# A change to a kernel

A Trainium2 kernel in raw Bass. Each change is traced through the code before it is run; then its result is given, and at the end why.

## The inputs

From the reference program:

~~~python
D_MODEL = 1024
BATCH = 1
SEQ = 256
DEPTH = 2
GRID_W = 64
CTX_LEN = 256
N_MIXERS = 3
NORM_EPS = 1e-6
CHUNK = 64
GLA_HEADS = 4
GLA_KEY = D_MODEL // 2
GLA_VAL = D_MODEL
GLA_DK = GLA_KEY // GLA_HEADS
GLA_DV = GLA_VAL // GLA_HEADS
GLA_RANK = 16
GLA_GATE_NORM = 16.0
GLA_IN = 2 * GLA_KEY + 2 * GLA_VAL + 2 * GLA_RANK
RW_HEAD = 64
RW_HEADS = D_MODEL // RW_HEAD
RW_DECAY_LORA = 64
RW_A_LORA = 64
RW_G_LORA = 160
RW_GN_EPS = 64e-5
MB_INNER = 2 * D_MODEL
MB_HEADDIM = 64
MB_HEADS = MB_INNER // MB_HEADDIM
MB_GROUPS = 4
MB_HPG = MB_HEADS // MB_GROUPS
MB_STATE = 128
MB_BC = MB_GROUPS * MB_STATE
MB_CONV_W = 5
MB_CONV_CH = MB_INNER + 2 * MB_BC
MB_IN = 2 * MB_INNER + 2 * MB_BC + 2 * MB_HEADS
D_FF = 2816
N_EXPERTS = 8
TOP_K = 2
D_FF_EXPERT = 3584
N_GLA = len(range(0, DEPTH, N_MIXERS))
N_RWKV = len(range(1, DEPTH, N_MIXERS))
N_MAMBA = len(range(2, DEPTH, N_MIXERS))
N_DENSE = len(range(0, DEPTH, 2))
N_MOE = len(range(1, DEPTH, 2))
~~~

The reference program's inputs, by name, type and shape:

~~~text
x: float32 [1, 256, 1024]
c: float32 [1, 1024]
ctx: float32 [1, 256, 1024]
c_ctx: float32 [1024]
mod_w: float32 [2, 1024, 6144]
mod_b: float32 [2, 6144]
norm_g: float32 [2, 4, 1024]
gla_w_in: float32 [1, 1024, 3104]
gla_w_g2: float32 [1, 2, 16, 512]
gla_b_g: float32 [1, 2, 512]
gla_norm_g: float32 [1, 256]
gla_w_out: float32 [1, 1024, 1024]
rw_mu: float32 [1, 6, 1024]
rw_w_rkv: float32 [1, 3, 1024, 1024]
rw_w_o: float32 [1, 1024, 1024]
rw_w0: float32 [1, 2, 1024]
rw_w1: float32 [1, 2, 1024, 64]
rw_w2: float32 [1, 2, 64, 1024]
rw_a0: float32 [1, 2, 1024]
rw_a1: float32 [1, 2, 1024, 64]
rw_a2: float32 [1, 2, 64, 1024]
rw_g1: float32 [1, 1024, 160]
rw_g2: float32 [1, 160, 1024]
rw_k_k: float32 [1, 1024]
rw_k_a: float32 [1, 1024]
rw_r_k: float32 [1, 16, 64]
rw_ln_g: float32 [1, 1024]
rw_ln_b: float32 [1, 1024]
mb_w_in: float32 [0, 1024, 5184]
mb_conv_w: float32 [0, 5, 3072]
mb_conv_b: float32 [0, 3072]
mb_dt_bias: float32 [0, 2, 32]
mb_a_log: float32 [0, 2, 32]
mb_d: float32 [0, 32]
mb_norm_g: float32 [0, 2048]
mb_w_out: float32 [0, 2048, 1024]
ff_w_gu: float32 [1, 1024, 5632]
ff_w_d: float32 [1, 2816, 1024]
moe_router: float32 [1, 1024, 8]
moe_w_gu: float32 [1, 8, 1024, 7168]
moe_w_d: float32 [1, 8, 3584, 1024]
~~~

## The kernel

This version passes the check below. Parts that the changes do not touch are left out, as marked.

~~~python
import concourse.bass as bass
from concourse import mybir
from contextlib import ExitStack
import numpy as np
F32 = mybir.dt.float32
ALU = mybir.AluOpType
ACT = mybir.ActivationFunctionType
AX = mybir.AxisListType
P = 128
D = 1024
KT = D // P
SEG = 256
TOK = 2 * SEG
CH = 64
NCH = TOK // CH
EPS = 1e-6
GH, GDK, GDV, GRANK = 4, 128, 256, 16
GKEY, GVAL = GH * GDK, GH * GDV
DFF = 2816
FT = DFF // P
RING = 6
SLOT = 2048
PACKS = [[("mod_b", 96), ("c", 8), ("c_ctx", 8), ("gla_b_g", 8), ("gla_norm_g", 2)],
         [("norm_g", 64), ("rw_mu", 48), ("rw_w0", 16)],
         [("rw_a0", 16), ("rw_k_k", 8), ("rw_k_a", 8), ("rw_r_k", 8), ("rw_ln_g", 8), ("rw_ln_b", 8)]]
VEC = {}
# ... lines 27 to 31 left out
HP = D // P
SC = SEG // CH
GW = 64
GRK = 160
DECAY = float(np.exp(-0.5))
N_MASKS = 2 * (5 + 6 * 2 * 2)
NE, FE = 8, 3584
CAP = 112
PARTS = -(-SEG // CAP)
MORE_ITEMS = (PARTS - 1) * NE
GCOLS = 896
GT_N = GCOLS // P
GROUPS = FE // GCOLS
GU_UNITS, GU_RING, GU_SLOT = 2 * GROUPS * 4, 8, 2 * GCOLS
WD_UNITS, WD_RING, WD_SLOT = FE // SEG, 7, 2 * D
assert GU_UNITS % GU_RING == 0 and WD_UNITS % WD_RING == 0
def hybrid_backbone(nc, A, out):
    ctx = ExitStack()
    with ctx:
        def sb(name, cols):
            return ctx.enter_context(nc.sbuf_tensor(name, [P, cols], F32))
        def sem(name):
            return ctx.enter_context(nc.semaphore(name))
        X = sb("x_stream", KT * TOK)[:, :].rearrange("p (k t) -> p k t", k=KT)
        ARENA = 32000
# ... lines 57 to 65 left out
        masks2 = sb("masks2", 2 * P)
# ... lines 67 to 71 left out
        banks = ctx.enter_context(nc.psum_tensor("banks", [P, 8 * 512], F32))
        ps = [banks[:, 512 * i:512 * i + 512] for i in range(8)]
        def at(off, *dims):
            n = 1
            for d in dims:
                n *= d
            assert off + n <= ARENA, (off, n)
            v = arena[:, off:off + n]
            if len(dims) == 2:
                return v.rearrange("p (a b) -> p a b", a=dims[0])
            if len(dims) == 3:
                return v.rearrange("p (a b c) -> p a b c", a=dims[0], b=dims[1])
            return v
        x_tm = at(0, 4, D)
        packs = at(4096, 3, P)
        H = at(0, KT, TOK)
        Y1 = at(0, KT, TOK)
        Q = at(4096, GH, TOK)
        K = at(6144, GH, TOK)
        V = at(8192, 4, GVAL)
        O1 = at(8192, KT, TOK)
        R = at(12288, KT, TOK)
        GL = at(16384, TOK)
        LA = at(16896, GH, TOK)
        E = at(18944, GH, TOK)
        QF = at(20992, GH, TOK)
        KF = at(23040, GH, TOK)
        KDT = [at(25088 + 2048 * d, 4, GKEY) for d in range(2)]
        DEC = [at(29184 + 32 * d, GH, NCH) for d in range(2)]
        W2 = at(29248, 2, GKEY)
        ATT = at(18944, 2, TOK)
        ATB = at(19968, TOK)
        ST = at(20480, 2, GDV)
        KC = at(29248, GH, TOK)
        QD, KI = [QF, Q], [KF, K]
# ... lines 107 to 109 left out
        HID = at(4096, FT, TOK)
        SIL = at(15360, 4, TOK)
        O2 = at(17408, KT, TOK)
        KK, KEY = at(0, SC, HP, CH), at(2048, SC, HP, CH)
        AA = [at(4096 + 2048 * d, SC, HP, CH) for d in range(2)]
        SG = [at(8192 + 2048 * d, SC, HP, CH) for d in range(2)]
        VT = at(12288, SC, HP, CH)
        RR = at(14336, SC, HP, CH)
        YY = at(16384, SC, HP, CH)
        XX = at(16384, KT, SEG)
        HS = at(18432, KT, SEG)
        XJ = [at(20480 + 2048 * n, KT, SEG) for n in range(2)]
        WL, AL = at(24576, SEG), at(24832, SEG)
# ... lines 123 to 126 left out
        LM = [[at(30720 + 64 * (2 * m + q), CH) for q in range(2)] for m in range(6)]
        STRICT = [at(30720 + 64 * (12 + q), CH) for q in range(2)]
        INCL = [at(30720 + 64 * (14 + q), CH) for q in range(2)]
        EYE2 = at(30720 + 64 * 16, CH)
        HEAD_ONES = at(31808, P)
        PC = [at(31936 + 8 * d, HP) for d in range(2)]
        KAM = at(31952, HP)
        def halves(v):
            return [v[:, 512 * n:512 * n + 512].rearrange("p (a b) -> p a b", a=HP) for n in range(2)]
        twins = [arena[:, 18432 + 1024 * n:18432 + 1024 * n + 1024] for n in range(11)]
        twins += [ring[:, 1024 * n:1024 * n + 1024] for n in range(RING * SLOT // 1024)] + [sq[:, :], ntmp[:, :]]
        WORK = []
        BLOCK_DIAGONAL = ("B", "K", "T", "NT", "A_bd", "Lak", "NTl", "TT", "X")
# ... lines 140 to 158 left out
        HTM = at(4096, 2, D)
        XG = at(6144, KT, CAP)
        HX = at(7040, FE // P, CAP)
        SX = at(10176, GT_N, CAP)
        YS = at(10960, D)
        PG = at(11984, 2, CAP)
        PW = at(12208, 2, CAP)
        PWT = at(12432, SEG)
        YA = at(12688, KT, SEG)
        RT = at(14736, KT, NE)
        LOG, SEL, EXL, RK0 = (at(14800 + 16 * n, 2, NE) for n in range(4))
        CMB, RK = (at(14864 + 16 * PARTS * n, 2, PARTS * NE) for n in range(2))
        GT, EQ = at(14960, 2, NE, NE), at(15088, 2, NE, NE)
        TRI = at(15216, NE, NE)
        SLOTS = at(15280, P)
        BEFORE = at(15408, P)
        MX = at(15536, 2)
        OT = at(15600, 2, D)
        OVER, BELOW, COUNT = (masks2[:, 16 * n:16 * n + MORE_ITEMS] for n in range(3))
        EXPERT = masks2[:, 48:48 + MORE_ITEMS].bitcast(mybir.dt.int32)
        more_i = masks2[:, 64:64 + 2 * MORE_ITEMS + 1].bitcast(mybir.dt.int32)
        gu_slots = [ring_arena[:, GU_SLOT * i:GU_SLOT * i + GU_SLOT] for i in range(GU_RING)]
        wd_slots = [arena[:, 17664 + WD_SLOT * i:17664 + WD_SLOT * i + WD_SLOT] for i in range(WD_RING)]
        S = {n: sem(n) for n in (
            "x_in vec_in small_in consts zeroed "
            "ff_mm x_t x_t_out vec_t vec_out csil csil_zero mod_mm mod_copy mod_sel mod_add mod_out "
            "sq_ready sq_used std_ready nt_ready h_ready post_done "
            "pj pj_out gla_prep_v gla_prep_s kd_t kd_t_out "
# ... lines 187 to 189 left out
            "st_zero off_zero u_ready b_mm b_out mean_mm mean_sub var_sq var_mm var_std yn gate_mm o_in "
            "h_tm h_tm_out rt_in logits ex_in ex_out sel pos route pg xg xg_out sil hh pwt pwt_out yd_out sc sc_out gu_used wd_used "
            "v_chain s_chain p_chain out_t out_c stored").split()}
        def mod(layer, j, k, sg):
            c = 96 * layer + 2 * (8 * j + k) + (1 - sg)
            return mods[:, c:c + 1]
        def pre_gain(layer, sub, k, sg):
            c = (layer * 4 + 2 * sub) * 16 + 2 * k + (1 - sg)
            return gain[:, c:c + 1]
        def post_gain(layer, sub, k, sg):
            c = (layer * 4 + 2 * sub + 1) * 16 + 2 * k + (1 - sg)
            return gain[:, c:c + 1]
        def second_items(eng, item):
            eng.wait_ge(S["route"], 1)
            with eng.Fori(0, MORE_ITEMS) as x:
                over = eng.value_load(more_i[0:1, bass.ds(x, 1)], min_val=0, max_val=1)
                n = eng.value_load(more_i[0:1, bass.ds(x + MORE_ITEMS, 1)], min_val=NE, max_val=NE + MORE_ITEMS)
                with eng.If(over > 0):
                    item(x, n)
            return eng.value_load(more_i[0:1, 2 * MORE_ITEMS:2 * MORE_ITEMS + 1], min_val=NE, max_val=NE + MORE_ITEMS)
        def two_banks(b):
            return banks[:, 512 * b:512 * b + 1024].rearrange("p (a b) -> p a b", a=HP)
        def by_chunk(bank):
            return bank[:, 0:SEG].rearrange("p (c t) -> p c t", c=SC)
        def tok_cols(sg):
            return slice(SEG * sg, SEG * sg + SEG)
# ... lines 216 to 223 left out
        N_SMALL = 2
        def cols256(w, n, width=256):
            v = w.rearrange("(k p) n -> p k n", p=P)
            return [v[:, :, i * 256:i * 256 + width] for i in range(n)]
        chunks, frees, first = [], [], {}
        def stream(name, views, said, start, step):
            first[name] = len(chunks)
            for i, v in enumerate(views):
                chunks.append(v)
                frees.append((S[said], start + step * (i + 1)))
        def mod_rounds(layer, r):
            w = A["mod_w"][layer]
            return [w[k * P:(k + 1) * P, 2048 * r:2048 * r + 2048].rearrange("(o p) n -> p o n", o=1) for k in range(KT)]
# ... lines 237 to 256 left out
        PROJ_END = [49 + 50, 49 + 50 + 60]
        KEY_PJ = [p + 34 for p in PJ1]
        MIX_DONE = [PJ1[sg] + n for sg, ns in enumerate(((1, 18, 42, 50), (1, 18, 42, 50, 58, 60))) for n in ns]
# ... lines 260 to 264 left out
        PE_STEPS, DV_STEPS, AC_STEPS = [], [], []
# ... lines 266 to 276 left out
            def __init__(self, steps, sems):
                self.steps, self.sems = steps, sems
            def value(self, lat, i, name):
                n = len(self.steps[lat])
                return SC * len(self.steps[0]) * lat + i * n + self.steps[lat].index(name) + 1
            def before(self, lat, i):
                return SC * len(self.steps[0]) * lat + i * len(self.steps[lat])
        PES, DVS, ACS = Steps(PE_STEPS, pe_s), Steps(DV_STEPS, dv_s), Steps(AC_STEPS, ac_s)
        all_scanned = SC * (len(PE_STEPS[0]) + len(PE_STEPS[1]))
        def slot(cid, k):
            v = ring[:, (cid % RING) * SLOT:(cid % RING + 1) * SLOT]
            return v.rearrange("p (k n) -> p k n", k=k)
        def arrived(eng, cid):
            eng.wait_ge(w_in[cid % RING], 16 * (cid // RING + 1))
        block = ctx.enter_context(nc.Block())
        @block.sync
        def _(sp):
# ... lines 294 to 323 left out
            def expert(e, n):
# ... lines 325 to 332 left out
                for u in range(WD_UNITS):
                    src = wd[e, SEG * u:SEG * u + SEG, :].rearrange("(k p) n -> p k n", p=P)
                    sp.wait_ge(S["wd_used"], WD_UNITS * n + u + 1)
                    sp.dma_start(wd_slots[u % WD_RING].rearrange("p (k n) -> p k n", k=2), src).then_inc(wd_in[u % WD_RING], 16)
            with sp.Fori(0, NE) as e:
                expert(e, e)
            def more(x, n):
                e = sp.value_load(EXPERT[0:1, bass.ds(x, 1)], min_val=0, max_val=NE - 1)
                expert(e, n)
# ... lines 342 to 346 left out
        def _(pool):
            g = nc.gpsimd
            n = [0]
            def link(ins):
                n[0] += 1
                ins.then_inc(S["p_chain"], 1)
                pool.wait_ge(S["p_chain"], n[0])
# ... lines 354 to 377 left out
                def select(v, op, base, mult, pattern):
                    g.affine_select(out=v[rows], in_=v[rows], compare_op=op, fill=0.0, base=base,
                                    pattern=pattern, channel_multiplier=mult).then_inc(S["masks1"], 1)
                    count[0] += 1
                    pool.wait_ge(S["masks1"], count[0])
# ... lines 383 to 424 left out
            pool.dma_start(GW2B[0:GRK - P, :], A["rw_g2"][0, P:GRK, :]).then_inc(S["rw_small"], 16)
            pool.wait_ge(S["post_done"], 3 * KT)
            pool.dma_start(RT[:, :, :], A["moe_router"][0].rearrange("(k p) n -> p k n", p=P)).then_inc(S["rt_in"], 16)
            link(g.memset(TRI[:, :, :], 1.0))
            link(g.memset(BEFORE[:, :], 1.0))
            link(g.memset(YA[:, :, :], 0.0))
            link(g.memset(YS[0:CAP, :], 0.0))
            link(g.memset(PWT[0:CAP, :], 0.0))
            g.affine_select(out=TRI[:, :, :], in_=TRI[:, :, :], compare_op=ALU.is_gt, fill=0.0, base=0,
                            pattern=[[1, NE], [-1, NE]], channel_multiplier=0).then_inc(S["consts"], 1)
            g.affine_select(out=BEFORE[:, :], in_=BEFORE[:, :], compare_op=ALU.is_gt, fill=0.0, base=0,
                            pattern=[[1, P]], channel_multiplier=-1).then_inc(S["consts"], 1)
            g.iota(SLOTS[:, :], pattern=[[1, P]], base=0, channel_multiplier=0, allow_small_or_imprecise_dtypes=True).then_inc(S["consts"], 1)
            pool.wait_ge(S["o_in"], HP)
            pool.wait_ge(S["b_mm"], HP)
            g.iota(EXPERT, pattern=[[0, PARTS - 1], [1, NE]], base=0, channel_multiplier=0).then_inc(S["consts"], 1)
        @block.tensor
        def _(pe):
            T = nc.tensor
            def norm_stats(n, width):
                for k in range(KT):
                    pe.wait_ge(S["sq_ready"], KT * n + k + 1)
                    T.matmul(ps[7][:, 0:width], ones[:, :], sq[:, (k % 2) * TOK:(k % 2) * TOK + width],
                             start=(k == 0), stop=(k == KT - 1)).then_inc(S["sq_used"], 1)
# ... lines 449 to 460 left out
            def mod_step(r, k, bank):
                arrived(pe, first[f"mod{r}"] + k)
                w = slot(first[f"mod{r}"] + k, 4)
                for j in range(4):
                    ins = T.matmul(bank[32 * j:32 * j + 32, :], csil[r // 3][:, k, :], w[:, j, :],
                                   start=(k == 0), stop=(k == KT - 1))
                ins.then_inc(S["mod_mm"], 1)
            def mod_select(r, bank):
                pe.wait_ge(S["mod_copy"], r + 1)
                pick = ident[:, :].rearrange("p (j b) -> p j b", b=32)[:, :, 0:2]
                for c in range(4):
                    ins = T.matmul(bank[:, 0:32].rearrange("p (j c s) -> p j c s", j=4, c=4)[:, :, c, :],
                                   mod_rows[r][:, c * P:c * P + P], pick, start=True, stop=True)
                ins.then_inc(S["mod_sel"], 1)
# ... lines 475 to 483 left out
            def next_bank():
                n = tile[0]
                tile[0] += 1
                if n >= 6:
                    pe.wait_ge(S["pj_out"], n - 5)
                return ps[n % 6]
            def project(cid, src, width, n_chunks):
                for i in range(n_chunks):
                    arrived(pe, cid + i)
                    w = slot(cid + i, KT)
                    for j in range(2):
                        b = next_bank()
                        for k in range(KT):
                            ins = T.matmul(b[:, 0:width], w[:, k, j * P:j * P + P], src[:, k, :],
                                           start=(k == 0), stop=(k == KT - 1))
                        ins.then_inc(S["pj"], 1)
# ... lines 500 to 512 left out
            def gate_tiles(d):
                for h in range(GH):
                    T.matmul(next_bank()[:, :], W2[0:32, d, h * P:h * P + P], GL[0:32, :],
                             start=True, stop=True).then_inc(S["pj"], 1)
            def keys_by_token(d):
                pe.wait_ge(S["gla_prep_v"], 5 * d + 5)
                for t in range(4):
                    n = 4 * d + t
                    if n >= 2:
                        pe.wait_ge(S["kd_t_out"], n - 1)
                    for h in range(GH):
                        ins = T.transpose(ps[6 + n % 2][:, h * P:h * P + P], E[:, h, t * P:t * P + P], ident[:, :])
                    ins.then_inc(S["kd_t"], 1)
# ... lines 526 to 549 left out
            for h in range(GH):
# ... lines 551 to 564 left out
                for i in range(NCH):
                    for d in range(2):
                        if i < NCH - 1:
# ... lines 568 to 572 left out
                            T.matmul(ps[4 + d + 2 * (n % 2)][:, 0:GDV],
                                     KDT[d][r0:r0 + CH, c // 2, h * P:h * P + P],
                                     V[r0:r0 + CH, c // 2, h * GDV:h * GDV + GDV],
                                     start=True, stop=True).then_inc(S["sup"], 1)
                    if i >= 1:
                        for d in range(2):
# ... lines 579 to 637 left out
            def mix(sg):
                pe.wait_ge(S["mix_ready"], jn[0] + 1)
                jn[0] += 1
                return XJ[(jn[0] - 1) % 2]
            def hidden(w, cols, src):
                b = next_bank()
                for k in range(KT):
                    ins = T.matmul(b[0:cols, 0:SEG], w[:, k, :], src[:, k, :], start=(k == 0), stop=(k == KT - 1))
                ins.then_inc(S["pj"], 1)
            def segment(sg):
                norm_stats(4 + sg, SEG)
                pe.wait_ge(S["rw_small"], 16 * 7 * (sg + 1))
                for w1, w2, hid in ((LW1, LW2, WL), (LA1, LA2, AL)):
                    hidden(w1, P, mix(sg))
                    pe.wait_ge(S["pj_out"], tile[0])
                    for d in range(2):
                        for p in range(HP):
                            T.matmul(next_bank()[:, 0:SEG], w2[CH * d:CH * d + CH, p * P:p * P + P],
                                     hid[CH * d:CH * d + CH, :], start=True, stop=True).then_inc(S["pj"], 1)
                project(first[f"rw_k{sg}"], mix(sg), SEG, 4)
                for p in range(HP):
# ... lines 659 to 661 left out
                    T.matmul(ps[6 + p % 2][:, 0:SEG], HEAD_ONES[:, :], sq[:, (p % 2) * TOK:(p % 2) * TOK + SEG],
                             start=True, stop=True).then_inc(S["kn_mm"], 1)
                project(first[f"rw_v{sg}"], mix(sg), SEG, 4)
                if sg:
# ... lines 666 to 674 left out
                def heads(d, name, b, terms, need):
                    for c, n in need:
                        pe.wait_ge(c.sems[d], c.value(lat, i, n))
                    for p in range(HP):
                        for q, (lhs, rhs) in enumerate(terms):
                            for r in rows:
                                ins = T.matmul(bank[d][b][r, p * CH:p * CH + CH], lhs[r, p, :], rhs[r, p, :],
                                               start=(q == 0), stop=(q == len(terms) - 1))
                    ins.then_inc(pe_s[d], 1)
                def pairs(d, name, out, terms, need):
                    for c, n in need:
                        pe.wait_ge(c.sems[d], c.value(lat, i, n))
                    for p in range(HP):
                        for q, (lhs, rhs) in enumerate(terms):
                            if rhs is None:
                                ins = T.transpose(out[:, p, :], lhs[:, p, :], ident[:, :])
                            else:
                                ins = T.matmul(out[:, p, :], lhs[:, p, :], rhs[:, p, :],
                                               start=(q == 0), stop=(q == len(terms) - 1))
                    ins.then_inc(pe_s[d], 1)
                def bk(d, b):
                    return bank[d][b].rearrange("p (a b) -> p a b", a=HP)
                def bk2(d, b):
                    return two_banks(4 * d + b)
# ... lines 699 to 745 left out
            for p in range(HP):
                pe.wait_ge(S["u_ready"], p + 1)
                if p >= 2:
                    pe.wait_ge(S["b_out"], p - 1)
                T.matmul(by_chunk(ps[p % 2]), HEAD_ONES[:, :], U1[:, :, p, :], start=True, stop=True).then_inc(S["b_mm"], 1)
            for p in range(HP):
                if p >= 2:
                    pe.wait_ge(S["mean_sub"], p - 1)
                T.matmul(by_chunk(ps[2 + p % 2]), HEAD_ONES[:, :], YY[:, :, p, :], start=True, stop=True).then_inc(S["mean_mm"], 1)
            pe.wait_ge(S["rw_small"], 16 * 16)
            for p in range(HP):
# ... lines 757 to 759 left out
                T.matmul(ps[4 + p % 2][:, 0:SEG], HEAD_ONES[:, :], sq[:, (p % 2) * TOK:(p % 2) * TOK + SEG],
                         start=True, stop=True).then_inc(S["var_mm"], 1)
                if p >= 2:
                    pe.wait_ge(S["o_in"], p - 1)
                T.matmul(ps[6 + p % 2][:, 0:SEG], GW2A[:, p * P:p * P + P], G1[:, :], start=True, stop=False)
                T.matmul(ps[6 + p % 2][:, 0:SEG], GW2B[0:GRK - P, p * P:p * P + P], G2, start=False,
                         stop=True).then_inc(S["gate_mm"], 1)
            pe.wait_ge(S["o_in"], HP)
            for i in range(4):
# ... lines 769 to 779 left out
            norm_stats(7, SEG)
            T.transpose(ps[5][:, 0:P], ident[:, :], ident[:, :]).then_inc(S["wd_used"], WD_RING)
            pe.wait_ge(S["h_ready"], 5 * KT)
            pe.wait_ge(S["consts"], 10)
# ... lines 784 to 794 left out
            pe.wait_ge(S["sel"], 1)
            T.matmul(ps[5][:, 0:NE], BEFORE[:, :], SEL[:, 0, :], start=True, stop=True)
            T.matmul(ps[5][:, NE:2 * NE], ones[:, :], SEL[:, 0, :], start=True, stop=False)
            T.matmul(ps[5][:, NE:2 * NE], BEFORE[:, :], SEL[:, 1, :], start=False, stop=True)
            for t in range(2):
                ins = T.matmul(ps[5][:, 2 * NE:3 * NE], ones[:, :], SEL[:, t, :], start=(t == 0), stop=(t == 1))
            ins.then_inc(S["pos"], 1)
            pe.wait_ge(S["h_tm_out"], 4)
            pe.wait_ge(S["route"], 1)
            def scatter(n, q):
                if q < 2:
                    pe.wait_ge(S["yd_out"], 2 * n)
                    pe.wait_ge(S["pwt_out"], n)
                else:
                    pe.wait_ge(S["sc_out"], 4 * n + q - 1)
                for k in (2 * q, 2 * q + 1):
                    ins = T.matmul(ps[4 + q % 2][:, (k % 2) * SEG:(k % 2) * SEG + SEG], YS[0:CAP, k * P:k * P + P],
                                   PWT[0:CAP, :], start=True, stop=True)
                ins.then_inc(S["sc"], 1)
            def item(n):
                pe.wait_ge(S["pg"], 4 * n + 4)
                pe.wait_ge(S["pwt_out"], n)
                pe.wait_ge(S["sc_out"], 4 * n)
                for q in range(2):
                    for k in range(4 * q, 4 * q + 4):
                        for t in range(2):
                            ins = T.matmul(ps[4 + q][:, (k % 4) * CAP:(k % 4) * CAP + CAP], HTM[:, t, k * P:k * P + P],
                                           PG[:, t, :], start=(t == 0), stop=(t == 1))
                    ins.then_inc(S["xg"], 1)
                for g in range(GROUPS):
                    for half in range(2):
                        pe.wait_ge(S["sil" if half == 0 else "hh"], 2 * GROUPS * n + 2 * g)
                        for kp in range(4):
                            u = 8 * g + 4 * half + kp
                            pe.wait_ge(gu_in[u % GU_RING], 16 * (u // GU_RING + 1) + 16 * (GU_UNITS // GU_RING) * n)
                            if g == 0 and half == 0 and kp % 2 == 0:
                                pe.wait_ge(S["xg_out"], 2 * n + kp // 2 + 1)
                            w = gu_slots[u % GU_RING].rearrange("p (k n) -> p k n", k=2)
                            for c, kk in [(c, kk) for c in range(GT_N) for kk in range(2)]:
                                bank = ps[2 * half + c // 4]
                                for h in range(2):
                                    ins = T.matmul(bank[CH * h:CH * h + CH, (c % 4) * CAP:(c % 4) * CAP + CAP],
                                                   w[:, kk, c * P + CH * h:c * P + CH * h + CH], XG[:, 2 * kp + kk, :],
                                                   start=(kp == 0 and kk == 0 and c % 4 == 0), stop=(kp == 3 and kk == 1),
                                                   skip_group_check=True)
                            ins.then_inc(S["gu_used"], 1)
                    scatter(n, g)
                pe.wait_ge(S["sc_out"], 4 * n + 3)
                for t in range(2):
                    ins = T.transpose(ps[4][0:CAP, t * P:t * P + P], PW[:, t, :], ident[:, :])
                ins.then_inc(S["pwt"], 1)
                for u in range(WD_UNITS):
                    pe.wait_ge(wd_in[u % WD_RING], 16 * (u // WD_RING + 1) + 16 * (WD_UNITS // WD_RING) * n)
                    pe.wait_ge(S["hh"], 2 * GROUPS * n + 2 * ((2 * u + 1) // GT_N) + 2)
                    w = wd_slots[u % WD_RING].rearrange("p (k n) -> p k n", k=2)
                    for k in range(2):
                        for h in range(2):
                            ins = T.matmul(ps[6 + h][0:CAP, :], HX[:, 2 * u + k, :], w[:, k, 512 * h:512 * h + 512],
                                           start=(u == 0 and k == 0), stop=(u == WD_UNITS - 1 and k == 1))
                    ins.then_inc(S["wd_used"], 1)
            with pe.Fori(0, NE) as e:
                item(e)
            items = second_items(pe, lambda x, n: item(n))
            pe.wait_ge(S["sc_out"], 4 * items)
            for q in range(4):
                scatter(items, q)
            pe.wait_ge(S["sc_out"], 4 * items + 4)
            norm_stats(8, SEG)
            pe.wait_ge(S["post_done"], 4 * KT)
            for t in range(2):
                for q in range(2):
                    for k in range(4 * q, 4 * q + 4):
# ... lines 867 to 870 left out
        def _(act):
            C = nc.scalar
            n_link = [0]
            def link(ins):
                n_link[0] += 1
                ins.then_inc(S["s_chain"], 1)
                act.wait_ge(S["s_chain"], n_link[0])
            def norm_stats(n, src, width):
                for k in range(KT):
                    if KT * n + k >= 2:
                        act.wait_ge(S["sq_used"], KT * n + k - 1)
                    C.activation(sq[:, (k % 2) * TOK:(k % 2) * TOK + width], src[:, k, :], ACT.Square).then_inc(S["sq_ready"], 1)
                act.wait_ge(S["sq_used"], KT * n + KT)
                C.activation(std[:, 0:width], ps[7][:, 0:width], ACT.Sqrt, scale=1.0 / D, bias=EPS).then_inc(S["std_ready"], 1)
            def modulate(m, dst, layer, sub, segs):
                for k in range(KT):
                    act.wait_ge(S["nt_ready"], KT * m + k + 1)
                    for q, sg in enumerate(segs):
                        ins = C.activation(dst[:, k, q * SEG:(q + 1) * SEG],
                                           ntmp[:, (k % 2) * TOK + q * SEG:(k % 2) * TOK + (q + 1) * SEG], ACT.Identity,
                                           scale=pre_gain(layer, sub, k, sg), bias=mod(layer, 3 * sub, k, sg))
                    ins.then_inc(S["h_ready"], 1)
            for k in range(KT):
                act.wait_ge(S["x_t"], k + 1)
                C.copy(X[:, k, :], ps[k % 6][:, :]).then_inc(S["x_t_out"], 1)
            act.wait_ge(S["vec_out"], 3)
            act.wait_ge(S["csil_zero"], 1)
# ... lines 898 to 904 left out
            def empty(dst, func=ACT.Copy, rows=P, width=TOK, **kw):
                n = tile[0]
                tile[0] += 1
                act.wait_ge(S["pj"], n + 1)
                src = ps[n % 6][0:rows, 0:width]
                if len(dst.shape) == 3:
                    src = src.rearrange("p (c t) -> p c t", c=SC)
                C.activation(dst, src, func, **kw).then_inc(S["pj_out"], 1)
# ... lines 913 to 938 left out
            def empty_v(i):
                for t in range(4):
                    empty(V[:, t, i * 256:(i + 1) * 256], width=256)
            def empty_r(i):
                for k in (2 * i, 2 * i + 1):
                    empty(R[:, k, :], ACT.Silu)
            prep(0, empty_v)
            prep(1, empty_r)
            for h in range(GH):
                act.wait_ge(S["sinter"], 2 * (NCH - 1) * (h + 1))
                for vt in range(2):
                    C.copy(Y1[:, 2 * h + vt, :], ps[2 + vt][:, :]).then_inc(S["y_out"], 1)
            act.wait_ge(S["y_out"], 2 * GH)
            for h in range(GH):
# ... lines 953 to 975 left out
            for k in range(KT):
                C.copy(O2[:, k, :], ps[k][:, :]).then_inc(S["ffd_out"], 1)
            act.wait_ge(S["ffd_out"], KT)
            norm_stats(3, O2, TOK)
            def pairs(v, p):
                return v[:, :, p, :]
            def norm_root(sg, p):
                act.wait_ge(S["kn_max"], HP * sg + p + 1)
                q = slice((p % 2) * TOK, (p % 2) * TOK + SEG)
                C.activation(ntmp[:, q], ntmp[:, q], ACT.Sqrt).then_inc(S["kn_sqrt"], 1)
# ... lines 986 to 1017 left out
            def before_scan(g):
                for d in range(2):
                    w = WORK[d]
                    act.wait_ge(pre_v[d], 3 * g + 2)
                    C.activation(w["e1"], w["e1"], ACT.Exp, scale=-DECAY).then_inc(pre_s[d], 1)
                    C.activation(w["e3"], w["sum"], ACT.Exp, scale=DECAY).then_inc(pre_s[d], 1)
                    act.wait_ge(pre_s[d], 3 * g + 2)
                    C.activation(w["e2"], w["sum"], ACT.Exp, scale=-DECAY).then_inc(pre_s[d], 1)
            def scan(lat, i):
                def step(d, dst, src, func, scale, need):
                    for c, n in need:
                        act.wait_ge(c.sems[d], c.value(lat, i, n))
                    C.activation(dst, src, func, scale=scale).then_inc(ac_s[d], 1)
                def bk(d, b):
                    return ps[4 * d + b][:, :].rearrange("p (a b) -> p a b", a=HP)
# ... lines 1033 to 1092 left out
            modulate(4, H3, 1, 1, (1,))
            for n in range(4):
                act.wait_ge(S["h_tm"], n + 1)
                C.copy(HTM[:, n // 2, 512 * (n % 2):512 * (n % 2) + 512], ps[n][:, :]).then_inc(S["h_tm_out"], 1)
            act.wait_ge(S["ex_in"], 1)
            C.activation(EXL[:, :, :], EXL[:, :, :], ACT.Exp).then_inc(S["ex_out"], 1)
            def item(n):
                for q in range(2):
                    act.wait_ge(S["xg"], 2 * n + q + 1)
                    C.copy(XG[:, 4 * q:4 * q + 4, :], ps[4 + q][:, 0:4 * CAP].rearrange("p (a b) -> p a b", a=4))                        .then_inc(S["xg_out"], 1)
                for g in range(GROUPS):
                    act.wait_ge(S["gu_used"], GU_RING + GU_UNITS * n + 8 * g + 4)
                    act.wait_ge(S["hh"], 2 * GROUPS * n + 2 * g)
                    C.activation(SX[:, 0:4, :], ps[0][:, 0:4 * CAP].rearrange("p (a b) -> p a b", a=4), ACT.Silu).then_inc(S["sil"], 1)
                    C.activation(SX[:, 4:7, :], ps[1][:, 0:3 * CAP].rearrange("p (a b) -> p a b", a=3), ACT.Silu).then_inc(S["sil"], 1)
                act.wait_ge(S["pwt"], n + 1)
                C.copy(PWT[0:CAP, :], ps[4][0:CAP, 0:SEG]).then_inc(S["pwt_out"], 1)
                act.wait_ge(S["wd_used"], WD_RING + WD_UNITS * (n + 1))
                for h in range(2):
                    C.copy(YS[0:CAP, 512 * h:512 * h + 512], ps[6 + h][0:CAP, :]).then_inc(S["yd_out"], 1)
            with act.Fori(0, NE) as e:
                item(e)
            items = second_items(act, lambda x, n: item(n))
            act.wait_ge(S["sc_out"], 4 * items + 4)
            norm_stats(8, YA, SEG)
            for n in range(4):
                act.wait_ge(S["out_t"], n + 1)
                C.copy(OT[:, n // 2, 512 * (n % 2):512 * (n % 2) + 512], ps[n][:, :]).then_inc(S["out_c"], 1)
        @block.vector
        def _(dve):
            Vv = nc.vector
            n_link = [0]
            def link(ins):
                n_link[0] += 1
                ins.then_inc(S["v_chain"], 1)
                dve.wait_ge(S["v_chain"], n_link[0])
            def get_rstd(n, width, ready="std_ready"):
                dve.wait_ge(S[ready], n + 1)
                link(Vv.reciprocal(rstd[:, 0:width], std[:, 0:width]))
            def normalise(n, m, src, width):
                get_rstd(n, width)
                for k in range(KT):
                    if KT * m + k >= 2:
                        dve.wait_ge(S["h_ready"], KT * m + k - 1)
                    Vv.tensor_tensor(ntmp[:, (k % 2) * TOK:(k % 2) * TOK + width], src[:, k, :], rstd[:, 0:width],
                                     ALU.mult).then_inc(S["nt_ready"], 1)
            def post(n, src, width, layer, sub, segs):
                get_rstd(n, width)
                for k in range(KT):
                    link(Vv.tensor_tensor(src[:, k, :], src[:, k, :], rstd[:, 0:width], ALU.mult))
                    for q, sg in enumerate(segs):
                        cols = tok_cols(sg)
                        ins = Vv.scalar_tensor_tensor(X[:, k, cols], src[:, k, q * SEG:(q + 1) * SEG],
                                                      post_gain(layer, sub, k, sg), X[:, k, cols], ALU.mult, ALU.add)
                    ins.then_inc(S["post_done"], 1)
                    dve.wait_ge(S["post_done"], n_post[0] + k + 1)
                n_post[0] += KT
            n_post = [0]
            def mod_copy(r, bank):
                dve.wait_ge(S["mod_mm"], KT * (r + 1))
                Vv.tensor_copy(mod_rows[r], bank[:, :]).then_inc(S["mod_copy"], 1)
            def add_bias(r, bank):
                dve.wait_ge(S["mod_sel"], r + 1)
                b = VEC["mod_b"] + 16 * r
                Vv.tensor_tensor(mods[:, 32 * r:32 * r + 32].rearrange("p (j s) -> p j s", s=2),
                                 bank[:, 0:32].rearrange("p (j s) -> p j s", s=2),
                                 vecs[:, b:b + 16].unsqueeze(2).to_broadcast([P, 16, 2]), ALU.add).then_inc(S["mod_add"], 1)
                dve.wait_ge(S["mod_add"], r + 1)
            def pre_gains(layer, sub):
                m = mods[:, 96 * layer:96 * layer + 96].rearrange("p (j s) -> p j s", s=2)
                g = VEC["norm_g"] + 32 * layer + 16 * sub
                o = (layer * 4 + 2 * sub) * 16
                return Vv.scalar_tensor_tensor(gain[:, o:o + 16].rearrange("p (k s) -> p k s", s=2),
                                               m[:, 24 * sub + 8:24 * sub + 16, :], 1.0,
                                               vecs[:, g:g + 8].unsqueeze(2).to_broadcast([P, 8, 2]), ALU.add, ALU.mult)
            def post_gains(layer, sub):
                m = mods[:, 96 * layer:96 * layer + 96].rearrange("p (j s) -> p j s", s=2)
                g = VEC["norm_g"] + 32 * layer + 16 * sub + 8
                o = (layer * 4 + 2 * sub + 1) * 16
                return Vv.tensor_tensor(gain[:, o:o + 16].rearrange("p (k s) -> p k s", s=2),
                                        m[:, 24 * sub + 16:24 * sub + 24, :],
                                        vecs[:, g:g + 8].unsqueeze(2).to_broadcast([P, 8, 2]), ALU.mult)
# ... lines 1175 to 1184 left out
            for d in range(2):
# ... lines 1186 to 1206 left out
                for h in range(GH):
                    L = LA[:, h, :].rearrange("p (c t) -> p c t", t=CH)
# ... lines 1209 to 1213 left out
                dve.wait_ge(S["gla_prep_s"], 4 * d + 4)
                Vv.tensor_tensor(E[:, :, :], (K if d == 0 else KC)[:, :, :], E[:, :, :], ALU.mult).then_inc(S["gla_prep_v"], 1)
                if d == 1:
                    for r in (1, 2):
# ... lines 1218 to 1283 left out
            def minus(out_, a, b):
                link(Vv.tensor_tensor(out_, a, b, ALU.subtract))
            def negated(out_, a):
                link(Vv.tensor_scalar(out_, a, -1.0, None, ALU.mult))
# ... lines 1288 to 1345 left out
            def pick(v, d, g):
                return v[:, g % SC if d == 0 else SC - 1 - g % SC, :, :]
            def sums(g):
                for d in range(2):
                    w = WORK[d]
                    sg_c = pick(SG[d], d, g).rearrange("p a b -> p (a b)")
                    run = w["sum"].rearrange("p a b -> p (a b)")
                    if d == 1:
                        sg_c, run = sg_c[:, ::-1], run[:, ::-1]
                    Vv.tensor_tensor_scan(run, chunk_reset[:, :], sg_c, 0.0, ALU.mult, ALU.add).then_inc(pre_v[d], 1)
                for d in range(2):
                    w = WORK[d]
                    dve.wait_ge(pre_v[d], 3 * g + 1)
                    Vv.tensor_tensor(w["e1"], w["sum"], pick(SG[d], d, g), ALU.subtract).then_inc(pre_v[d], 1)
            def removal(g):
                for d in range(2):
                    dve.wait_ge(pre_s[d], 3 * g + 1)
                    Vv.tensor_tensor(WORK[d]["A"], pick(KK, d, g), WORK[d]["e1"], ALU.mult).then_inc(pre_v[d], 1)
            def scan(lat, i):
                w = WORK
                def bk(d, b):
                    return ps[4 * d + b][:, :].rearrange("p (a b) -> p a b", a=HP)
                def over(v):
                    return v.unsqueeze(1).to_broadcast([P, HP, CH])
                def vec(v):
                    return v.unsqueeze(2).to_broadcast([P, HP, CH])
                def need(d, *what):
                    for c, n in what:
                        dve.wait_ge(c.sems[d], c.value(lat, i, n))
                    dve.wait_ge(dv_s[d], DVS.before(lat, i) + said[d])
                def said_one(d):
                    said[d] += 1
                said = [0, 0]
                def mult(d, dst, a, b, *what):
                    need(d, *what)
                    Vv.tensor_tensor(dst, a, b, ALU.mult).then_inc(dv_s[d], 1)
                    said_one(d)
                def add(d, dst, a, b, *what):
                    need(d, *what)
                    Vv.tensor_tensor(dst, a, b, ALU.add).then_inc(dv_s[d], 1)
                    said_one(d)
                def by_blocks(d, dst, a, b):
                    for r in (slice(0, CH), slice(CH, P)):
                        mult(d, dst[r, :, r], a[r], b[r])
# ... lines 1390 to 1392 left out
                for d in range(2):
# ... lines 1394 to 1401 left out
                    need(d)
                    Vv.tensor_copy(PC[d], w[d]["e2"][:, :, CH - 1 if d == 0 else 0]).then_inc(dv_s[d], 1)
                    said_one(d)
                for d in range(2):
# ... lines 1406 to 1409 left out
                def blocks(v):
                    return v.rearrange("p a (q b) -> p (a q) b", q=2)
                def over2(v, n=2 * HP):
                    return v.unsqueeze(1).to_broadcast([P, n, v.shape[-1]])
                for d in range(2):
                    mult(d, blocks(w[d]["TT"]), blocks(w[d]["NT"]), over2(LM[0][d]), (ACS, "NT"))
                    need(d)
                    Vv.tensor_tensor(w[d]["TT"], over2(ident[:, :], HP), w[d]["TT"], ALU.subtract).then_inc(dv_s[d], 1)
                    said_one(d)
                    mult(d, blocks(w[d]["NTl"]), blocks(w[d]["NT"]), over2(LM[1][d]))
# ... lines 1420 to 1469 left out
            def bank3(b):
                return ps[b][:, 0:SEG].rearrange("p (c t) -> p c t", c=SC)
# ... lines 1472 to 1512 left out
            link(Vv.reciprocal(MX[:, :], MX[:, :]))
            for q in range(PARTS):
                link(Vv.tensor_tensor(CMB[:, :, NE * q:NE * q + NE], EXL[:, :, :], MX[:, :].unsqueeze(2).to_broadcast([P, 2, NE]), ALU.mult))
            dve.wait_ge(S["pos"], 1)
            link(Vv.scalar_tensor_tensor(RK0[:, :, :], ps[5][:, 0:2 * NE].rearrange("p (a b) -> p a b", a=2), 1.0,
                                         SEL[:, :, :], ALU.add, ALU.mult))
            for q in range(PARTS):
                link(Vv.tensor_scalar(RK[:, :, NE * q:NE * q + NE], RK0[:, :, :], -1.0 - float(CAP * q), None, ALU.add))
            for q in range(PARTS - 1):
                link(Vv.tensor_scalar(OVER[:, NE * q:NE * q + NE], ps[5][:, 2 * NE:3 * NE], CAP * (q + 1) + 0.5, None, ALU.is_gt))
            link(Vv.memset(BELOW, 1.0))
            link(Vv.tensor_tensor_scan(COUNT, BELOW, OVER, float(NE), ALU.mult, ALU.add))
            link(Vv.tensor_copy(more_i[:, 2 * MORE_ITEMS:2 * MORE_ITEMS + 1], COUNT[:, MORE_ITEMS - 1:MORE_ITEMS]))
            link(Vv.tensor_tensor(BELOW, COUNT, OVER, ALU.subtract))
            link(Vv.tensor_copy(more_i[:, 0:MORE_ITEMS], OVER))
            Vv.tensor_copy(more_i[:, MORE_ITEMS:2 * MORE_ITEMS], BELOW).then_inc(S["route"], 1)
            dve.wait_ge(S["route"], 1)
            def add_out(n, q):
                dve.wait_ge(S["sc"], 4 * n + q + 1)
                v = YA[:, 2 * q:2 * q + 2, :]
                Vv.tensor_tensor(v, v, ps[4 + q % 2][:, :].rearrange("p (a b) -> p a b", a=2), ALU.add).then_inc(S["sc_out"], 1)
            def item(x, n):
                dve.wait_ge(S["xg"], 2 * n)
                dve.wait_ge(S["pwt"], n)
                for t in range(2):
                    pos = RK[:, t, :][:, bass.ds(x, 1)]
                    wt = CMB[:, t, :][:, bass.ds(x, 1)]
                    Vv.tensor_scalar(PG[:, t, :], SLOTS[:, 0:CAP], pos, None, ALU.is_equal).then_inc(S["pg"], 1)
                    Vv.tensor_scalar(PW[:, t, :], SLOTS[:, 0:CAP], pos, wt, ALU.is_equal, ALU.mult).then_inc(S["pg"], 1)
                for g in range(GROUPS):
                    dve.wait_ge(S["sil"], 2 * GROUPS * n + 2 * g + 2)
                    dve.wait_ge(S["gu_used"], GU_RING + GU_UNITS * n + 8 * g + 8)
                    t0 = GT_N * g
                    Vv.tensor_tensor(HX[:, t0:t0 + 4, :], SX[:, 0:4, :], ps[2][:, 0:4 * CAP].rearrange("p (a b) -> p a b", a=4),
                                     ALU.mult).then_inc(S["hh"], 1)
                    Vv.tensor_tensor(HX[:, t0 + 4:t0 + 7, :], SX[:, 4:7, :], ps[3][:, 0:3 * CAP].rearrange("p (a b) -> p a b", a=3),
                                     ALU.mult).then_inc(S["hh"], 1)
                    add_out(n, g)
            with dve.Fori(0, NE) as e:
                item(e, e)
            items = second_items(dve, lambda x, n: item(x + NE, n))
            for q in range(4):
                add_out(items, q)
            post(8, YA, SEG, 1, 1, (1,))
_INS = ["x", "c", "ctx", "c_ctx", "mod_w", "mod_b", "norm_g", "gla_w_in", "gla_w_g2", "gla_b_g", "gla_norm_g",
        "gla_w_out", "rw_mu", "rw_w_rkv", "rw_w_o", "rw_w0", "rw_w1", "rw_w2", "rw_a0", "rw_a1", "rw_a2", "rw_g1",
        "rw_g2", "rw_k_k", "rw_k_a", "rw_r_k", "rw_ln_g", "rw_ln_b", "ff_w_gu", "ff_w_d", "moe_router", "moe_w_gu",
        "moe_w_d"]
def kernel(**inputs):
    import concourse.bacc as bacc
    from concourse.bass_utils import run_bass_kernel_spmd
    nc = bacc.Bacc("TRN2", target_bir_lowering=False, num_devices=1)
    arrays, aps = {}, {}
    for name in _INS:
        a = np.ascontiguousarray(inputs[name])
        arrays["in_" + name] = a
        aps[name] = nc.dram_tensor("in_" + name, a.shape, mybir.dt.from_np(a.dtype), kind="ExternalInput").ap()
    out = nc.dram_tensor("out", (1, SEG, D), F32, kind="ExternalOutput").ap()
    hybrid_backbone(nc, aps, out)
    return run_bass_kernel_spmd(nc, [arrays], core_ids=[0]).results[0]["out"]
~~~

## The check

Each version is built for the chip and then run in the instruction-level simulator with its race detector on. The run must end, and the outputs must be finite and agree with the reference within bounds. A version can fail by a data race, a semaphore race, a deadlock, NaN or inf, wrong values, a read of memory that it has not written, or a refusal by the build. The simulator fills memory that was never written with NaN and refuses most reads of bytes that still belong to an earlier tile.

## Change 1, to the kernel above

~~~diff
--- before.py
+++ after.py
@@ -38,7 +38,8 @@
 NE, FE = 8, 3584
 CAP = 112
 PARTS = -(-SEG // CAP)
-MORE_ITEMS = (PARTS - 1) * NE
+MORE_PARTS = (PARTS - 1) * NE
+MORE_ITEMS = (2 * SEG - 1) // CAP
 GCOLS = 896
 GT_N = GCOLS // P
 GROUPS = FE // GCOLS
@@ -174,9 +175,11 @@
         BEFORE = at(15408, P)
         MX = at(15536, 2)
         OT = at(15600, 2, D)
-        OVER, BELOW, COUNT = (masks2[:, 16 * n:16 * n + MORE_ITEMS] for n in range(3))
-        EXPERT = masks2[:, 48:48 + MORE_ITEMS].bitcast(mybir.dt.int32)
+        OVER, BELOW, COUNT = (masks2[:, 16 * n:16 * n + MORE_PARTS] for n in range(3))
+        EXPERT = masks2[:, 48:48 + MORE_PARTS].bitcast(mybir.dt.int32)
         more_i = masks2[:, 64:64 + 2 * MORE_ITEMS + 1].bitcast(mybir.dt.int32)
+        MORE_ON, MORE_PART = masks2[:, 96:96 + MORE_ITEMS], masks2[:, 112:112 + MORE_ITEMS]
+        PICK = masks2[:, 128:128 + MORE_ITEMS * MORE_PARTS].rearrange("p (a b) -> p a b", a=MORE_ITEMS)
         gu_slots = [ring_arena[:, GU_SLOT * i:GU_SLOT * i + GU_SLOT] for i in range(GU_RING)]
         wd_slots = [arena[:, 17664 + WD_SLOT * i:17664 + WD_SLOT * i + WD_SLOT] for i in range(WD_RING)]
         S = {n: sem(n) for n in (
@@ -203,9 +206,8 @@
             eng.wait_ge(S["route"], 1)
             with eng.Fori(0, MORE_ITEMS) as x:
                 over = eng.value_load(more_i[0:1, bass.ds(x, 1)], min_val=0, max_val=1)
-                n = eng.value_load(more_i[0:1, bass.ds(x + MORE_ITEMS, 1)], min_val=NE, max_val=NE + MORE_ITEMS)
                 with eng.If(over > 0):
-                    item(x, n)
+                    item(eng.value_load(more_i[0:1, bass.ds(x + MORE_ITEMS, 1)], min_val=0, max_val=MORE_PARTS - 1), x + NE)
             return eng.value_load(more_i[0:1, 2 * MORE_ITEMS:2 * MORE_ITEMS + 1], min_val=NE, max_val=NE + MORE_ITEMS)
         def two_banks(b):
             return banks[:, 512 * b:512 * b + 1024].rearrange("p (a b) -> p a b", a=HP)
@@ -428,7 +430,6 @@
             link(g.memset(TRI[:, :, :], 1.0))
             link(g.memset(BEFORE[:, :], 1.0))
             link(g.memset(YA[:, :, :], 0.0))
-            link(g.memset(YS[0:CAP, :], 0.0))
             link(g.memset(PWT[0:CAP, :], 0.0))
             g.affine_select(out=TRI[:, :, :], in_=TRI[:, :, :], compare_op=ALU.is_gt, fill=0.0, base=0,
                             pattern=[[1, NE], [-1, NE]], channel_multiplier=0).then_inc(S["consts"], 1)
@@ -803,7 +804,7 @@
             pe.wait_ge(S["route"], 1)
             def scatter(n, q):
                 if q < 2:
-                    pe.wait_ge(S["yd_out"], 2 * n)
+                    pe.wait_ge(S["yd_out"], 2 * n + 2)
                     pe.wait_ge(S["pwt_out"], n)
                 else:
                     pe.wait_ge(S["sc_out"], 4 * n + q - 1)
@@ -811,10 +812,10 @@
                     ins = T.matmul(ps[4 + q % 2][:, (k % 2) * SEG:(k % 2) * SEG + SEG], YS[0:CAP, k * P:k * P + P],
                                    PWT[0:CAP, :], start=True, stop=True)
                 ins.then_inc(S["sc"], 1)
-            def item(n):
+            def item(n, first):
                 pe.wait_ge(S["pg"], 4 * n + 4)
                 pe.wait_ge(S["pwt_out"], n)
-                pe.wait_ge(S["sc_out"], 4 * n)
+                pe.wait_ge(S["sc_out"], 4 * n if first else 4 * n + 4)
                 for q in range(2):
                     for k in range(4 * q, 4 * q + 4):
                         for t in range(2):
@@ -838,7 +839,8 @@
                                                    start=(kp == 0 and kk == 0 and c % 4 == 0), stop=(kp == 3 and kk == 1),
                                                    skip_group_check=True)
                             ins.then_inc(S["gu_used"], 1)
-                    scatter(n, g)
+                    if first:
+                        scatter(n, g)
                 pe.wait_ge(S["sc_out"], 4 * n + 3)
                 for t in range(2):
                     ins = T.transpose(ps[4][0:CAP, t * P:t * P + P], PW[:, t, :], ident[:, :])
@@ -853,11 +855,14 @@
                                            start=(u == 0 and k == 0), stop=(u == WD_UNITS - 1 and k == 1))
                     ins.then_inc(S["wd_used"], 1)
             with pe.Fori(0, NE) as e:
-                item(e)
-            items = second_items(pe, lambda x, n: item(n))
-            pe.wait_ge(S["sc_out"], 4 * items)
+                item(e, True)
             for q in range(4):
-                scatter(items, q)
+                scatter(NE, q)
+            def more(x, n):
+                item(n, False)
+                for q in range(4):
+                    scatter(n + 1, q)
+            items = second_items(pe, more)
             pe.wait_ge(S["sc_out"], 4 * items + 4)
             norm_stats(8, SEG)
             pe.wait_ge(S["post_done"], 4 * KT)
@@ -1096,7 +1101,12 @@
                 C.copy(HTM[:, n // 2, 512 * (n % 2):512 * (n % 2) + 512], ps[n][:, :]).then_inc(S["h_tm_out"], 1)
             act.wait_ge(S["ex_in"], 1)
             C.activation(EXL[:, :, :], EXL[:, :, :], ACT.Exp).then_inc(S["ex_out"], 1)
+            def down_out(n):
+                act.wait_ge(S["wd_used"], WD_RING + WD_UNITS * n)
+                for h in range(2):
+                    C.copy(YS[0:CAP, 512 * h:512 * h + 512], ps[6 + h][0:CAP, :]).then_inc(S["yd_out"], 1)
             def item(n):
+                down_out(n)
                 for q in range(2):
                     act.wait_ge(S["xg"], 2 * n + q + 1)
                     C.copy(XG[:, 4 * q:4 * q + 4, :], ps[4 + q][:, 0:4 * CAP].rearrange("p (a b) -> p a b", a=4))                        .then_inc(S["xg_out"], 1)
@@ -1107,12 +1117,10 @@
                     C.activation(SX[:, 4:7, :], ps[1][:, 0:3 * CAP].rearrange("p (a b) -> p a b", a=3), ACT.Silu).then_inc(S["sil"], 1)
                 act.wait_ge(S["pwt"], n + 1)
                 C.copy(PWT[0:CAP, :], ps[4][0:CAP, 0:SEG]).then_inc(S["pwt_out"], 1)
-                act.wait_ge(S["wd_used"], WD_RING + WD_UNITS * (n + 1))
-                for h in range(2):
-                    C.copy(YS[0:CAP, 512 * h:512 * h + 512], ps[6 + h][0:CAP, :]).then_inc(S["yd_out"], 1)
             with act.Fori(0, NE) as e:
                 item(e)
             items = second_items(act, lambda x, n: item(n))
+            down_out(items)
             act.wait_ge(S["sc_out"], 4 * items + 4)
             norm_stats(8, YA, SEG)
             for n in range(4):
@@ -1522,16 +1530,26 @@
                 link(Vv.tensor_scalar(OVER[:, NE * q:NE * q + NE], ps[5][:, 2 * NE:3 * NE], CAP * (q + 1) + 0.5, None, ALU.is_gt))
             link(Vv.memset(BELOW, 1.0))
             link(Vv.tensor_tensor_scan(COUNT, BELOW, OVER, float(NE), ALU.mult, ALU.add))
-            link(Vv.tensor_copy(more_i[:, 2 * MORE_ITEMS:2 * MORE_ITEMS + 1], COUNT[:, MORE_ITEMS - 1:MORE_ITEMS]))
-            link(Vv.tensor_tensor(BELOW, COUNT, OVER, ALU.subtract))
-            link(Vv.tensor_copy(more_i[:, 0:MORE_ITEMS], OVER))
-            Vv.tensor_copy(more_i[:, MORE_ITEMS:2 * MORE_ITEMS], BELOW).then_inc(S["route"], 1)
+            link(Vv.tensor_copy(more_i[:, 2 * MORE_ITEMS:2 * MORE_ITEMS + 1], COUNT[:, MORE_PARTS - 1:MORE_PARTS]))
+            def by_item(v):
+                return v.unsqueeze(1).to_broadcast([P, MORE_ITEMS, MORE_PARTS])
+            link(Vv.tensor_tensor(PICK, SLOTS[:, NE + 1:NE + 1 + MORE_ITEMS].unsqueeze(2).to_broadcast([P, MORE_ITEMS, MORE_PARTS]),
+                                  by_item(COUNT), ALU.is_equal))
+            link(Vv.tensor_tensor(PICK, PICK, by_item(OVER), ALU.mult))
+            link(Vv.reduce_sum(MORE_ON, PICK, axis=AX.X))
+            link(Vv.tensor_tensor(PICK, PICK, by_item(SLOTS[:, 0:MORE_PARTS]), ALU.mult))
+            link(Vv.reduce_sum(MORE_PART, PICK, axis=AX.X))
+            link(Vv.tensor_copy(more_i[:, 0:MORE_ITEMS], MORE_ON))
+            Vv.tensor_copy(more_i[:, MORE_ITEMS:2 * MORE_ITEMS], MORE_PART).then_inc(S["route"], 1)
             dve.wait_ge(S["route"], 1)
             def add_out(n, q):
                 dve.wait_ge(S["sc"], 4 * n + q + 1)
                 v = YA[:, 2 * q:2 * q + 2, :]
                 Vv.tensor_tensor(v, v, ps[4 + q % 2][:, :].rearrange("p (a b) -> p a b", a=2), ALU.add).then_inc(S["sc_out"], 1)
-            def item(x, n):
+            def item(x, n, first):
+                if not first:
+                    for q in range(4):
+                        add_out(n, q)
                 dve.wait_ge(S["xg"], 2 * n)
                 dve.wait_ge(S["pwt"], n)
                 for t in range(2):
@@ -1547,10 +1565,11 @@
                                      ALU.mult).then_inc(S["hh"], 1)
                     Vv.tensor_tensor(HX[:, t0 + 4:t0 + 7, :], SX[:, 4:7, :], ps[3][:, 0:3 * CAP].rearrange("p (a b) -> p a b", a=3),
                                      ALU.mult).then_inc(S["hh"], 1)
-                    add_out(n, g)
+                    if first:
+                        add_out(n, g)
             with dve.Fori(0, NE) as e:
-                item(e, e)
-            items = second_items(dve, lambda x, n: item(x + NE, n))
+                item(e, e, True)
+            items = second_items(dve, lambda x, n: item(x + NE, n, False))
             for q in range(4):
                 add_out(items, q)
             post(8, YA, SEG, 1, 1, (1,))
~~~

### Trace

1. The hunks in diff order.
- Constants: `MORE_PARTS = 16` takes the old meaning (PARTS = 3, NE = 8), and `MORE_ITEMS = 511 // 112 = 4`.
- `masks2`: OVER, BELOW, COUNT and EXPERT are sized by MORE_PARTS. `more_i` shrinks to 9 words. MORE_ON, MORE_PART and PICK are new.
- `second_items`: the part index is now loaded inside the If, and the item number is `x + NE`.
- Pool: the YS memset goes.
- PE: `scatter` waits `yd_out` 2n+2. `item(n, first)` waits `sc_out` 4n or 4n+4 and scatters inside only if first. After the loop come four `scatter(NE, q)`, then `more`. The wait `sc_out >= 4 * items` goes.
- ACT: the YS copies move into `down_out(n)` at the start of an item, with one more at the end.
- DVE: the PICK arithmetic is new. `item(x, n, first)` does its adds first when not `first`.

2. Is four slots enough? The routed total is 256 tokens times 2, so 512. An expert needs 113 tokens for one further part and 225 for two. Combinations such as 4×113 = 452 and 225+225 = 450 give four. Five would need at least 225+225+113 = 563, more than 512. Four suffices.

3. Layout of `masks2`, 256 columns: OVER 0–15, BELOW 16–31, COUNT 32–47, EXPERT 48–63, more_i 64–72, MORE_ON 96–99, MORE_PART 112–115, PICK 128–191. Nothing overlaps and all of it fits.

4. Is the selection right? `Vv.tensor_tensor_scan(COUNT, BELOW, OVER, float(NE), ALU.mult, ALU.add)` gives COUNT[j] = 8 plus the number of overs through j. SLOTS[9:13] holds 9, 10, 11, 12. PICK[x, j] is 1 where COUNT[j] = 9+x, and the product with OVER keeps only the first such j. MORE_ON is therefore 1 for x below the count and 0 beyond. The product with SLOTS[0:16] sums to j, between 0 and 15, inside the load's bound of 15. RK is read at j+8, at most 23 of 24 columns. EXPERT[j] is j mod 8. Each intermediate is fp32, written under `link`, with operands in SBUF and shapes [P,4,16] reduced to [P,4]. The last copy carries `route`, which every reader awaits.

5. Does `x + NE` equal the old item number? The active x are contiguous from 0, so the items are 8, 9, and so on. The final count `COUNT[:, 15]` is 8 plus the number of overs, at most 12. It agrees.

6. With the memset gone, who writes YS before `scatter(0, 0)`? `down_out(0)` waits `wd_used >= 7`, met by the ident transpose with WD_RING, and copies ps[6] and ps[7], rows 0 to 111, all 512 columns. Those banks hold older results: `keys_by_token` fills all 512 columns of both. They are finite in a passing kernel, and PWT is still memset to 0, so the product adds zero. The 7 comes from a PE instruction after `norm_stats(7, SEG)`, and the Trainium skill's TensorE page says matmuls complete in program order, so no PE write listed before it is still open. Whether lines 784 to 794 touch ps[6] is not shown; ACT reaches this point after `ex_in`, and the question cannot be settled further.

7. Middle trip, n = 3, the YS hand-over. ACT waits `wd_used >= 7 + 42 = 49`, the last down unit of item 2, then raises `yd_out` to 8. PE `scatter(3, 0)` waits 2·3+2 = 8. ACT's overwrite of YS against the reads by `scatter(2, q)`: those precede item 2's down units on PE, so 49 covers them. PE next writes ps[6] in item 3's down units, after `scatter(3, 0)` saw 8. Both directions close.

8. Deadlock at the boundary? PE `scatter(8, 0)` needs `yd_out` 18. ACT gives it from `item(8)` if a second item exists, else from `down_out(items)` with items = 8. DVE adds `add_out(8, q)` at the start of the second item or in the final loop. `scatter(8, 2)` needs `sc_out` 33, which is add 8,0. If item 8 runs, PE then waits `sc_out` 36, already produced before DVE waits `xg` 16 and writes PG. No cycle shows.

9. The removed wait now. Formerly, after the loop, `pe.wait_ge(S["sc_out"], 4 * items)` stood before the trailing scatters. For n inside the loop `item` waits `sc_out` 4n before touching ps[4] or ps[5]. What guards the banks for `scatter(NE, q)`? For q = 0 and 1 the waits are `yd_out >= 18` and `pwt_out >= 8` only. Bank ps[4]: its last users are `add_out(7, 2)`, covered by item 7's `sc_out >= 31`, and ACT's PWT copy, covered by `pwt_out` 8. That bank is closed.

10. Bank ps[5], q = 1. The last reader is DVE's `add_out(7, 3)`, since q % 2 = 1, and it raises `sc_out` from 31 to 32. Item 7 on PE waits only `4 * n + 3` = 31, which needs adds 7,0 to 7,2. Could another wait carry the order?
- The down units wait `hh` up to 8·7 + 2·(27//7) + 2 = 64. The 64th `hh` is DVE's second product of group 3, issued before `add_out(7, 3)`, so its completion says nothing about the later add.
- `yd_out` 18 comes from ACT after `wd_used` 7+112 = 119, a PE count.
- `pwt_out` 8 comes from ACT after `pwt` 8, again a PE count; ACT's other waits in item 7 are on `wd_used`, `xg`, `gu_used` and `hh`, the last at most 62.
- The weight loads on sync wait `wd_used` in the printed part. The unprinted part would need a wait on `sc_out`, which nothing printed suggests.
- `pg` for item 8 would follow the add, but PE waits it only in `item(8, False)`, after these scatters.
So the PE write of ps[5] in `scatter(8, 1)` is unordered with DVE's read of the same bank. The first wait reaching 32 is `scatter(8, 2)`'s 33, one scatter too late. The Trainium skill's PSUM page warns that a TensorE write and a VectorE access to one bank and quadrant must be kept apart by a semaphore.

11. Does it depend on the routing? No: `scatter(NE, 1)` runs always. In time, fourteen down units separate the two accesses, so values would probably survive; that is distance, not order. The later transitions close: `item(n, False)` waits 4n+4, covering `add_out(n, 3)` before `scatter(n + 1, 1)`.

12. Weighing: selection arithmetic, layout, YS initialisation and semaphore totals hold. The one open pair is ps[5], written by PE in `scatter(8, 1)` while nothing makes `add_out(7, 3)` finish, and it exists on every input. The race detector is expected to report it as a data race before any value is compared.

Verdict before the run: it fails with a data race (chance of passing: 7 in 100).

### Result

The version failed with a data race.

~~~text
PsumBankConflict: PSUM bank conflict (core 0): PE WRITE(banks) and the earlier DVE READ(banks) both use PSUM bank 5, partitions 0-31, and nothing orders them: the earlier instruction is DVE instruction #1166 and engine PE is only synchronized with DVE instructions through #1165.
Prior Instruction I-15137 : DVE TensorTensor wait:S[sc]>=R[DVE_tmp_15134] out=[dt.float32@ring_arena_set+26512:[[44288, 128], [1, 512]]] in=[dt.float32@ring_arena_set+26512:[[44288, 128], [1, 512]], dt.float32@banks_set+2560:[[4096, 128], [1, 512]]] op=AluOpType.add  update:S[sc_out]++1
Current Instruction I-9528 :  PE Matmult wait:S[pwt_out]>=8 out=[dt.float32@banks_set+2560:[[4096, 128], [1, 256]]] in=[dt.float32@ring_arena_set+24720:[[44288, 112], [1, 256]], dt.float32@ring_arena_set+23504:[[44288, 112], [1, 128]]] start_tensor_calc=True stop_tensor_calc=True tile_size=(128, 128) tile_position=(0, 0) 
~~~

## Trying a fix

Step 10 found this fault. The Matmult waiting `pwt_out` >= 8 is `scatter(8, 1)`; the DVE add #1166 reading bank 5 is `add_out(7, 3)`, and PE is synchronized only through #1165. One wait for `sc_out` 32 before the first `scatter(NE, q)` supplies the order.

~~~diff
--- before.py
+++ after.py
@@ -857,4 +857,5 @@
             with pe.Fori(0, NE) as e:
                 item(e, True)
+            pe.wait_ge(S["sc_out"], 4 * NE)
             for q in range(4):
                 scatter(NE, q)
~~~

The 32nd `sc_out` comes from `add_out(7, 3)`, so its read of ps[5] ends before `scatter(8, 1)` writes. That add needs only `sc` 32 from `scatter(7, 3)`, issued earlier on PE, so no cycle arises and no count changes. Later items already wait `4 * n + 4`. The remaining risk is a fault hidden behind this one: the PICK arithmetic, the registers in `second_items`, or ps[6] in lines left out. None shows in the printed code. Chance of passing: 88 in 100.

The patched version passed the check.

The run confirms the missing order and shows no second fault in the simulator; the patched version was not run on a chip. The patch cures the fault and keeps the change. It holds `scatter(8, 0)` too, which uses `ps[4]`: the orders needed for that bank are `sc_out` 31 and `pwt_out` 8, and PE already waits for both. "needs only `sc` 32" is too narrow: in DVE's order `add_out(7, 3)` also follows waits for `sil` 64 and `gu_used` 264.

## Why change 1 failed

The rule is on the Trainium skill's PSUM page: a TensorE write and a VectorE read of one bank and quadrant must not overlap. Before the change, `pe.wait_ge(S["sc_out"], 4 * items)` kept them apart when no second item ran (items 8); when one ran, the wait for `sc_out` 32 at the start of `item(8)` did. By that page an overlap on trn2 raises `PSUM_COLLISION`, and the colliding read mostly returns wrong data; whether the two ever meet is unclear (not run).

The trace in hindsight. The forecast before the first run was right, and for the true cause. Steps 9 and 10 decided it: the old wait is gone, item 7's wait stops at 31, the 64th `hh` precedes `add_out(7, 3)`, and `yd_out` 18 and `pwt_out` 8 rest on PE counts. Recounting gives 7 + 14 · 8 = 119 for `wd_used`, 62 as ACT's highest `hh` wait and 33 as the first `sc_out` wait past 32, all as the trace has them.

Step 6 left the unprinted lines 784 to 794 open for `ps[6]`, and step 10 leaned on unprinted sync lines. The message settles the second, since PE is not synchronized with #1166. The passing run of the patched version, which keeps the new YS start-up, shows no fault in the simulator for the first.

To carry over. When a change moves work across the end of a loop or drops the wait before it, recount each PSUM bank's last access by another engine against the waits that remain, since a total one short (31 for 32) can leave one bank open.
